# A change to a kernel

A Trainium2 kernel in Tile. Each change is traced through the code before it is run; then its result is given, and at the end why.

## The inputs

From the reference program:

~~~python
D_MODEL = 1024
BATCH = 1
SEQ = 1024
DEPTH = 1
N_META = 16
D_MIX = D_MODEL
EPS = 1e-6
DIFF_HEADS = 4
DIFF_QK_DIM = 64
DIFF_V_DIM = 2 * DIFF_QK_DIM
DIFF_WIDTH = DIFF_HEADS * DIFF_V_DIM
ATTN_BLOCK = 128
REL_BUCKETS = 32
REL_MAX_DIST = 128
HGRN_HEADS = 4
HGRN_EXPAND = 128
HGRN_WIDTH = D_MIX - DIFF_WIDTH
HGRN_HEAD_V = HGRN_WIDTH // HGRN_HEADS
HGRN_KDIM = HGRN_HEADS * HGRN_EXPAND
HGRN_CHUNK = 16
COL_SIZES = [DIFF_HEADS * 2 * DIFF_QK_DIM,
             DIFF_HEADS * 2 * DIFF_QK_DIM,
             DIFF_WIDTH,
             HGRN_KDIM,
             HGRN_KDIM,
             HGRN_WIDTH,
             HGRN_WIDTH]
IN_COLS = sum(COL_SIZES)
SPLITS = [int(s) for s in np.cumsum(COL_SIZES)[:-1]]
D_FF = 2816
CONV_WIDTH = 3
kernel_name = "hymba_diffattn_hgrn2_convffn_layer"
_drawn_inputs = setup_inputs
def setup_inputs(seed: int = 0) -> dict:
    key = jax.random.key(seed)
    ks = jax.random.split(key, 17)
    f32 = jnp.float32
    def nrm(k, shape, s):
        return jax.random.normal(k, shape, f32) * s
    def gain(k, shape):
        return 1.0 + 0.02 * jax.random.normal(k, shape, f32)
    return {
        "x": nrm(ks[0], (BATCH, SEQ, D_MODEL), 1.0),
        "meta_tokens": nrm(ks[1], (N_META, D_MODEL), 1.0),
        "rel_bias_table": nrm(ks[2], (REL_BUCKETS, DIFF_HEADS), 0.5),
        "hgrn_lb_logits": nrm(ks[3], (DEPTH + 1, HGRN_KDIM), 0.1),
        "ln_mix_pre": gain(ks[4], (DEPTH, D_MODEL)),
        "ln_mix_post": gain(ks[5], (DEPTH, D_MODEL)),
        "w_in": nrm(ks[6], (DEPTH, D_MODEL, IN_COLS), D_MODEL ** -0.5),
        "diff_lambda": nrm(ks[7], (DEPTH, 4, DIFF_QK_DIM), 0.1),
        "diff_subln": gain(ks[8], (DEPTH, DIFF_V_DIM)),
        "hgrn_gnorm": gain(ks[9], (DEPTH, HGRN_HEAD_V)),
        "w_out": nrm(ks[10], (DEPTH, D_MIX, D_MODEL), D_MIX ** -0.5),
        "ln_ffn_pre": gain(ks[11], (DEPTH, D_MODEL)),
        "ln_ffn_post": gain(ks[12], (DEPTH, D_MODEL)),
        "w_ffn_up": nrm(ks[13], (DEPTH, D_MODEL, 2 * D_FF), D_MODEL ** -0.5),
        "ffn_conv_w": nrm(ks[14], (DEPTH, CONV_WIDTH, 2 * D_FF), CONV_WIDTH ** -0.5),
        "ffn_conv_b": nrm(ks[15], (DEPTH, 2 * D_FF), 0.01),
        "w_ffn_down": nrm(ks[16], (DEPTH, D_FF, D_MODEL), D_FF ** -0.5),
    }
def setup_inputs(seed=0):
    import zlib
    import numpy as np
    out = dict(_drawn_inputs(seed))
    spreads = {}
    factors = {'ln_mix_post': 3.299,
     'diff_subln': 4.154,
     'hgrn_gnorm': 5.17,
     'ln_ffn_pre': 3.39,
     'ln_ffn_post': 4.999,
     'ffn_conv_b': 6.939}
    for name, (base, spread) in spreads.items():
        noise = np.random.default_rng([zlib.crc32(name.encode()), seed]).standard_normal(out[name].shape)
        drawn = base * np.exp(spread * noise) if base else spread * noise
        out[name] = __import__('jax').numpy.asarray(drawn.astype(out[name].dtype))
    for name, factor in factors.items():
        out[name] = (out[name] * factor).astype(out[name].dtype)
    return out
~~~

## The kernel

This version passes the check below. Parts that the changes do not touch are left out, as marked.

~~~python
import math
from contextlib import ExitStack, nullcontext
import concourse.bass as bass
import concourse.tile as tile
from concourse import mybir
from concourse._compat import with_exitstack
from concourse.masks import make_identity
F32 = mybir.dt.float32
F32R = mybir.dt.float32r
U8 = mybir.dt.uint8
AF = mybir.ActivationFunctionType
ALU = mybir.AluOpType
AX = mybir.AxisListType
PSUM = bass.MemoryType.PSUM
P = 128
META = 16
SEQ = 1024
L = META + SEQ
D = 1024
KD = D // P
DFF = 2816
NF = DFF // P
HEADS = 4
NBLK = 9
EPS = 1e-6
BIG = 9.0e18
NEG = -3.0e38
GROUPS = [(0, 3), (3, 6), (6, 9)]
WN = [258, 256]
C0 = [0, 514]
FA, FH, FO = 840, 800, 740
SUMS = 6
def start(i):
    return 0 if i == 0 else META + P * (i - 1)
def rows(i):
    return META if i == 0 else P
class Ordered:
    def __init__(self, tc, engine, state):
        self.tc, self.engine, self.state = tc, engine, state
    def __getattr__(self, name):
        call = getattr(self.engine, name)
        def issue(*args, **kw):
            ins = call(*args, **kw)
            return self.tc.keep_in_program_order(ins) if self.state["ordered"] else ins
        return issue
def interleave(dense, sides, fill, lead=0):
    sides = list(sides)
    live = True
    def feed(budget):
        nonlocal live
        while live and budget > 0:
            c = next(dense, False)
            if c is False:
                live = False
            elif c is None:
                return
            else:
                budget -= c
    feed(lead)
    while sides:
        for s in list(sides):
            c = next(s, False)
            if c is False:
                sides.remove(s)
                continue
            feed(fill * (c or 1))
    feed(1e12)
@with_exitstack
def layer_kernel(ctx: ExitStack, tc: tile.TileContext, x, meta, table, lbl, gpre, gpost, win,
# ... lines 70 to 72 left out
    V, A = Ordered(tc, nc.vector, state), Ordered(tc, nc.scalar, state)
    G = Ordered(tc, nc.gpsimd, state)
    T, SY = nc.tensor, nc.sync
    def pool(name, bufs, side="left", space=None):
        kw = {"side": side} if space is None else {"space": space}
        cm = tc.tile_pool(name=name, bufs=bufs, reuse_waits="tile", **kw)
        return cm, cm.__enter__()
    def close(*cms):
        for cm in cms:
            cm.__exit__(None, None, None)
    A.preload_act_table_set("natural_log_exp_and_others")
    ctx.enter_context(tc.manual_schedule(engines={mybir.EngineType.PE}))
    c_cm, cp = pool("const", 1)
    w_cm, wp = pool("weights", 1, "right")
    d_cm, dp = pool("scratch", 1, space=bass.MemoryType.DRAM)
    p_cm, pp = pool("ps0", 1, space=PSUM)
    deep = {"ip": 3, "m": 5}
    def const(shape, name, dt=F32):
        return cp.tile(shape, dt, tag=name, name=name)
    ident = const([P, P], "ident")
    make_identity(nc, ident)
    eps = const([P, 1], "eps")
    G.memset(eps, EPS)
    one = const([P, 1], "one")
    G.memset(one, 1.0)
    lb = const([P, HEADS], "lb")
    omlb = const([P, HEADS], "omlb")
    nomlb = const([P, HEADS], "nomlb")
    sub8 = const([P, 1], "sub8")
    gn = const([P, 1], "gn")
    nlam = const([P, 1], "nlam")
    cwt = const([P, 2 * NF, 3], "cwt")
    cbt = const([P, 2 * NF], "cbt")
    m0 = const([P, 2, KD, 2], "m0", F32R)
    hsc = dp.tile([SEQ, D], F32, tag="hsc", name="hsc")
    gsc = dp.tile([DFF, SEQ], F32, tag="gsc", name="gsc")
    tsc = dp.tile([4, DFF // 2, 512], F32, tag="tsc", name="tsc")
    msc = dp.tile([NBLK, P, 2, KD * P], F32, tag="msc", name="msc")
    rsc = dp.tile([HEADS, P * 384], F32, tag="rsc", name="rsc")
    def ps_in(name):
        return pp.tile([P, 512], F32, tag="ip", name=name, bufs=deep["ip"])
    def ps_m(name):
        return pp.tile([P, 512], F32, tag="m", name=name, bufs=deep["m"])
    def ps_s(name):
        return pp.tile([P, 2, 512], F32, tag="S", name=name)
    def split(hi, lo, raw, eng=None, after=None):
        A.copy(hi, raw)
        with nullcontext() if after is None else tc.issue_after(after.ins):
            (eng or G).tensor_tensor(lo, raw, hi.bitcast(F32), op=ALU.subtract)
    def load_split(src, name, where=None, bufs=4):
        raw = wp.tile([P, 512], F32, tag="wr", name=f"wr_{name}", bufs=3)
        hi = (where or wp).tile([P, 512], F32R, tag="wh", name=f"wh_{name}", bufs=bufs)
        lo = (where or wp).tile([P, 512], F32R, tag="wl", name=f"wl_{name}", bufs=bufs)
        last_load.append(SY.dma_start(raw, src))
        split(hi, lo, raw)
        return hi, lo
    def rstd_of(dst, ss, n):
        A.activation(dst, ss, AF.Ln, bias=eps[: dst.shape[0]], scale=1.0 / n)
        A.activation(dst, dst, AF.Exp, scale=-0.5)
    mx_cm, mxp = pool("mix", 1)
    def long_tile(name):
        return mxp.tile([P, 8, WN[0]], F32, tag="X0", name=name).rearrange("p a c -> p (a c)")
    def parts_tile(name):
        return mxp.tile([P, 2, 384], F32R, tag="ms", name=f"ms{name}", bufs=2)
    def parts_store(k, b0, b1, m, off):
        n = b1 - b0
        for l in range(2):
            SY.dma_start(msc[b0:b1, :, l, P * k:P * k + P].rearrange("b p c -> p b c"),
                         m[:, l, off:off + P * n].bitcast(F32).rearrange("p (b c) -> p b c", c=P))
    ws_cm, wsp = pool("wdsums", 6)
    at_cm, atp = pool("at", 1)
    ahi = atp.tile([P, KD, L], F32R, tag="ahi", name="ahi")
    alo = atp.tile([P, KD, L], F32R, tag="alo", name="alo")
    last_load = []
    at_p_cm, ap_ = pool("attn", 1, "right")
    z_cm, zp = pool("pre", 2, "right")
    def load_m(m, name, where=None, bufs=4):
        return [load_split(win[m][:, 512 * c: 512 * (c + 1)], f"{name}_{c}", where, bufs) for c in range(2)]
    def proj_group(g, parts, name, evac):
        b0, b1 = GROUPS[g]
        t0, t1 = start(b0), start(b1 - 1) + P
        n = t1 - t0
        pt = ps_in(f"pi_{name}_{g}")
        for k in range(KD):
            yield from proj_step(pt[:, :n], parts, k, t0, t1, lambda: evac(g, b0, b1, t0, t1, pt[:, :n]))
    def proj_step(pt, parts, k, t0, t1, evac):
        cost = max(115.0, 0.42 * (t1 - t0))
        hi, lo = parts[k // 4]
        s = slice(P * (k % 4), P * (k % 4 + 1))
        T.matmul(pt, hi[:, s], ahi[:, k, t0:t1], start=(k == 0), stop=False)
        yield cost
        T.matmul(pt, hi[:, s], alo[:, k, t0:t1], start=False, stop=False)
        yield cost
        T.matmul(pt, lo[:, s], ahi[:, k, t0:t1], start=False, stop=(k == KD - 1))
        if k == KD - 1:
            evac()
        yield cost
    gb = zp.tile([P, D], F32, tag="gb", name="gb", bufs=1)
    ones = zp.tile([P, 384], F32, tag="rb", name="ones", bufs=1)[:1, :P]
    G.memset(ones, 1.0)
    xts, xss = {}, {}
    def spare_tile(tag):
        return mxp.tile([P, 8, WN[0]], F32, tag=tag, name=f"{tag}_in").rearrange("p a c -> p (a c)")
    def load_x(i, where=None):
        xts[i] = zp.tile([P, D], F32, tag="xt", name=f"xt{i}", bufs=3) if where is None else where
        SY.dma_start(xts[i][: rows(i)], meta if i == 0 else x[P * (i - 1): P * i, :])
    def pre_stat(i):
        r = rows(i)
        xss[i] = zp.tile([P, D], F32, tag="xs", name=f"xs{i}", bufs=3)
        ss = zp.tile([P, 1], F32, tag="ss", name=f"ss{i}", bufs=3)
        A.activation(xss[i][:r], xts[i][:r], AF.Square, accum_out=ss[:r])
        rstd_of(ss[:r], ss[:r], D)
        return ss
    def pre_scale(i, half, ss):
        r = rows(i)
        cs = slice(512 * half, 512 * half + 512)
        V.scalar_tensor_tensor(xss[i][:r, cs], xts[i][:r, cs], ss[:r], gb[:r, cs], ALU.mult, ALU.mult)
    def pre_turn(i, half, pt):
        r = rows(i)
        for j in range(4):
            k = 4 * half + j
            T.transpose(pt[:, j * r:(j + 1) * r], xss[i][:r, P * k: P * (k + 1)], ident[:r, :r])
        pv = pt[:, : 4 * r].rearrange("p (k t) -> p k t", k=4)
        return pv, slice(4 * half, 4 * half + 4), slice(start(i), start(i) + r)
    def pre_hi(pv, ks, s):
        return A.copy(ahi[:, ks, s], pv)
    def pre_lo(pv, ks, s):
        return V.tensor_tensor(alo[:, ks, s], pv, ahi[:, ks, s].bitcast(F32), op=ALU.subtract)
    def pre_block(i):
        with tc.issue_after(last_hi.ins):
            ss = pre_stat(i)
        for half in range(2):
            pre_scale(i, half, ss)
        outs = [pre_turn(i, half, ps_m(f"px{i}_{half}")) for half in range(2)]
        for out_ in outs:
            pre_hi(*out_)
        for out_ in outs:
            pre_lo(*out_)
        yield
    def smalls():
        lg = zp.tile([P, 2, HEADS], F32, tag="lg", name="lg", bufs=1)
# ... lines 214 to 219 left out
        lmx = zp.tile([P, HEADS], F32, tag="lmx", name="lmx", bufs=1)
# ... lines 221 to 229 left out
    def lam_terms():
        lv = zp.tile([P, 4, 64], F32, tag="lv", name="lv", bufs=1)
        SY.dma_start(lv, lamv.to_broadcast([P, 256]))
        le = zp.tile([P, 2], F32, tag="le", name="le", bufs=1)
        for l in range(2):
            V.tensor_tensor(lv[:, 2 * l], lv[:, 2 * l], lv[:, 2 * l + 1], op=ALU.mult)
            V.reduce_sum(le[:, l:l + 1], lv[:, 2 * l], axis=AX.X)
        A.activation(le, le, AF.Exp)
        V.tensor_tensor(nlam, le[:, 1:2], le[:, 0:1], op=ALU.subtract)
        V.tensor_scalar(nlam, nlam, -(0.8 - 0.6 * math.exp(0.0)), None, ALU.add)
    def bias_tables():
        oh = zp.tile([32, 384], F32, tag="oh", name="oh", bufs=1)
        SY.dma_start(oh, onehot)
        tb = zp.tile([32, HEADS], F32, tag="tb", name="tb", bufs=1)
        SY.dma_start(tb, table)
        tbb = zp.tile([32, HEADS, P], F32, tag="tbb", name="tbb", bufs=1)
        V.tensor_copy(tbb, tb.rearrange("b (h o) -> b h o", o=1).to_broadcast([32, HEADS, P]))
        for h in range(HEADS):
            pt = ps_m(f"pb{h}")
            T.matmul(pt[:, :384], tbb[:, h], oh, start=True, stop=True)
            rb = zp.tile([P, 384], F32, tag="rb", name=f"rb{h}", bufs=1)
# ... lines 251 to 255 left out
    def to_nat(dst, srcT, b0, b1, name):
        pt = ps_m(f"pn_{name}")
        j0 = max(b0, 1)
        off = start(j0) - start(b0)
        n = b1 - j0
        if b0 == 0:
            T.transpose(pt[:, 256:384], srcT[:, :P], ident)
        for j in range(n):
            T.transpose(pt[:, P * j: P * (j + 1)], srcT[:, off + P * j: off + P * (j + 1)], ident)
        if b0 == 0:
            A.copy(dst[:META, 0], pt[:META, 256:384])
        A.copy(dst[:, j0:b1], pt[:, : P * n].rearrange("p (j c) -> p j c", c=P))
    def sigmoid(dst, e, src):
        A.activation(e, src, AF.Exp, scale=-1.0)
        V.tensor_scalar(e, e, BIG, None, ALU.min)
        A.activation(e, e, AF.Ln, bias=one)
        A.activation(dst, e, AF.Exp, scale=-1.0)
# ... lines 273 to 275 left out
    def carried():
        tails = list(carry)
        carry.clear()
        return tails
    def hgrn_in(h):
        t = {
            "f": hp.tile([P, L], F32, tag="f", name=f"f{h}"),
            "kr": hp.tile([P, L], F32, tag="kr", name=f"kr{h}"),
            "vn": hp.tile([P, NBLK, P], F32, tag="vn", name=f"vn{h}"),
# ... lines 285 to 288 left out
        def ev_f(g, b0, b1, t0, t1, pt):
            fs = t["f"][:, t0:t1]
            sigmoid(fs, t["kr"][:, t0:t1], pt)
            A.activation(t["kr"][:, t0:t1], fs, AF.Identity, bias=omlb[:, h:h + 1], scale=nomlb[:, h:h + 1])
            A.activation(fs, fs, AF.Identity, bias=lb[:, h:h + 1], scale=omlb[:, h:h + 1])
        def ev_q(g, b0, b1, t0, t1, pt):
            A.mul(t["q"][:, t0:t1], pt, 128 ** -0.5)
        def ev_i(g, b0, b1, t0, t1, pt):
            ht = hp.tile([P, 384], F32, tag="ht", name=f"ht{h}_{g}", bufs=3)
            A.copy(ht[:, : t1 - t0], pt)
            late.append((t["vn"], ht, b0, b1, f"vh{h}_{g}"))
        def ev_g(g, b0, b1, t0, t1, pt):
            if g == 0:
                t["gate"] = hp.tile([P, L], F32, tag="gate", name=f"gate{h}")
            s = hp.tile([P, 384], F32, tag="sg", name=f"sg{h}_{g}")[:, : t1 - t0]
            sigmoid(s, s, pt)
            V.tensor_tensor(t["gate"][:, t0:t1], pt, s, op=ALU.mult)
        return t, [(16 + h, f"hf{h}", ev_f), (12 + h, f"hq{h}", ev_q), (20 + h, f"hi{h}", ev_i), (24 + h, f"hg{h}", ev_g)]
    def flush():
        while late:
            to_nat(*late.pop(0))
    def hgrn_head(t, done=None):
        h, f, kr, vn = t["h"], t["f"], t["kr"], t["vn"]
        big = range(1, NBLK)
        t1 = hp.tile([P, L // 2], F32, tag="tt", name=f"tt{h}")
        t2 = hp.tile([P, 384], F32, tag="ht", name=f"t2{h}", bufs=3)[:, : L // 4]
        tree = [f, t1, t2]
        a32 = hp.tile([P, 384], F32, tag="sg", name=f"a32{h}")[:, :256].rearrange("p (n c) -> p n c", n=8)
        def q(t0, t1_):
            return t["q"][:, t0:t1_]
        def halve(src, dst):
            pr = src.rearrange("p (b two) -> p b two", two=2)
            halved[0] = G.tensor_tensor(dst, pr[:, :, 0], pr[:, :, 1], op=ALU.mult)
        halve(f, t1)
        halve(t1, t2)
        def diag():
            pt = ps_m(f"pd{h}")
            for b in big:
                for g in range(4):
                    r0 = start(b) + 32 * g
                    T.matmul(pt[32 * g:32 * g + 32, 32 * (b - 1):32 * b], kr[:, r0:r0 + 32], q(r0, r0 + 32), start=True, stop=True)
            T.matmul(pt[:META, 256:272], kr[:, :META], q(0, META), start=True, stop=True)
            V.tensor_tensor(q(0, L), q(0, L), f, op=ALU.mult)
            V.tensor_tensor(a32, pt[:, :256].rearrange("p (n c) -> p n c", n=8),
                            ident32.rearrange("p (o c) -> p o c", o=1).to_broadcast([P, 8, 32]), op=ALU.mult)
            V.tensor_tensor(am[:META, 8, :META], pt[:META, 256:272], ident32[:META, :META], op=ALU.mult)
# ... lines 335 to 392 left out
        def chain(g):
# ... lines 394 to 396 left out
            kn = hp.tile([P, 3, P], F32, tag="ht", name=f"kn{nm}", bufs=3)
# ... lines 398 to 406 left out
            for c in range(nn):
                b = b0 + c
                ns = hp.tile([P, P], F32, tag="st", name=f"st{nm}_{c}", bufs=5)
# ... lines 410 to 415 left out
            po = ps_s(f"po{nm}")[:, 0]
            for c, b in enumerate(blks):
                vs = slice(c * P, (c + 1) * P)
                T.matmul(po[:, vs], am[:, b - 1 if b else 8], vn[:, b], start=True, stop=(b == 0))
                if b:
                    T.matmul(po[:, vs], q(start(b), start(b) + P), states[b], start=False, stop=True)
            on, ss = norm_tiles(nm)
            for c in range(3):
                A.activation(on[:, c], po[:, c * P:(c + 1) * P], AF.Square, accum_out=ss[:, c:c + 1])
            t0, t9 = start(b0), start(b1 - 1) + P
            tail = normed(4 + h, b0, po[:, : 3 * P].rearrange("p (n c) -> p n c", n=3), on, ss, P, 3, gn, nm, q(t0, t9), t["gate"][:, t0:t9])
            next(tail)
            yield
            if b1 == NBLK and done is None:
                carry.append(tail)
                return
            yield from tail
            if done is not None:
                done.update(blks)
# ... lines 435 to 443 left out
    def norm_tiles(nm):
        return (hp.tile([P, 3, P], F32, tag="on", name=f"on{nm}", bufs=2),
                hp.tile([P, 8], F32, tag="nss", name=f"nss{nm}", bufs=2))
    def normed(k, b0, src, on, ss, C, n, gain, nm, raw=None, gate=None):
# ... lines 448 to 456 left out
        W = start(b0 + n - 1) + rows(b0 + n - 1) - start(b0)
# ... lines 458 to 463 left out
        else:
            V.scalar_tensor_tensor(raw, pt[:, :W], gain, gate, ALU.mult, ALU.mult)
        def halves(hi, lo, cols):
            A.copy(hi, raw[:, cols])
            V.tensor_tensor(lo, raw[:, cols], hi.bitcast(F32), op=ALU.subtract)
        if b0 == 0:
            halves(m0[:, 0, k], m0[:, 1, k], slice(META - 2, META))
        first = max(b0, 1)
        if b0 + n > first:
            w = P * (b0 + n - first)
            m = parts_tile(nm)
            halves(m[:, 0, :w], m[:, 1, :w], slice(W - w, W))
            parts_store(k, first, b0 + n, m, 0)
        yield 1
    kl = [ap_.tile([P, L], F32R, tag=f"kl{m}", name=f"kl{m}") for m in range(2)]
    for m in range(2):
        G.memset(kl[m][64 * (1 - m): 64 * (2 - m)].bitcast(F32), 0.0)
    az = [ap_.tile([P, P], F32, tag=f"az{m}", name=f"az{m}") for m in range(2)]
    for m in range(2):
        G.memset(az[m], 0.0)
    def attn_in(h):
        qs = [ap_.tile([P, L], F32R, tag=f"q{m}", name=f"q{m}_{h}") for m in range(2)]
        ks = [ap_.tile([P, L], F32R, tag=f"k{m}", name=f"k{m}_{h}") for m in range(2)]
        vn = ap_.tile([P, NBLK, P], F32, tag="avn", name=f"avn{h}")
        G.memset(vn[:, 0], 0.0)
        rr = ap_.tile([P, 256], F32, tag="rr", name=f"rr{h}")
        own = [slice(0, 64), slice(64, 128)]
        oth = [slice(64, 128), slice(0, 64)]
        def ev_q(g, b0, b1, t0, t1, pt):
            for m in range(2):
                A.mul(qs[m][own[m], t0:t1], pt[own[m]], 0.125)
            for m in range(2):
                V.scalar_tensor_tensor(qs[m][oth[m], t0:t1], pt[own[m]], 0.125, qs[m][own[m], t0:t1].bitcast(F32), ALU.mult, ALU.subtract)
        def ev_k(g, b0, b1, t0, t1, pt):
            for m in range(2):
                A.copy(ks[m][own[m], t0:t1], pt[own[m]])
            for m in range(2):
                V.tensor_tensor(kl[m][own[m], t0:t1], pt[own[m]], ks[m][own[m], t0:t1].bitcast(F32), op=ALU.subtract)
            for m in range(2):
                A.copy(ks[m][oth[m], t0:t1], ks[m][own[m], t0:t1].bitcast(F32))
        def ev_v(g, b0, b1, t0, t1, pt):
            vt = ap_.tile([P, 384], F32, tag="vt", name=f"vt{h}_{g}", bufs=1)
            A.copy(vt[:, : t1 - t0], pt)
            late.append((vn, vt, b0, b1, f"va{h}_{g}"))
        return (qs, ks, vn, rr), [(h, f"dq{h}", ev_q), (4 + h, f"dk{h}", ev_k), (8 + h, f"dv{h}", ev_v)]
    def attn(h, tens):
# ... lines 510 to 512 left out
        def scores(i):
            r = rows(i)
            q0 = start(i)
            W = q0 + r
            nm = f"{h}_{i}"
            pb = ap_.tile([P, 2, L], F32, tag="pb", name=f"pb{nm}", bufs=2)
            st = ap_.tile([P, 12], F32, tag="st", name=f"ast{nm}", bufs=3)
# ... lines 520 to 522 left out
            def qk_mm(dst, m, c0, n):
                T.matmul(dst, qs[m][:, q0:q0 + P], ks[m][:, c0:c0 + n], start=True, stop=False)
                T.matmul(dst, qs[m][:, q0:q0 + P], kl[m][:, c0:c0 + n], start=False, stop=True)
            nmx, sm, rc = st[:r, 0:2], st[:r, 2:4], st[:r, 4:5]
            if W <= 512:
                S = ps_s(f"S{nm}")
# ... lines 529 to 535 left out
            else:
                for m in range(2):
                    S = ps_s(f"S{nm}_{m}")
# ... lines 539 to 547 left out
                    else:
                        E = ps_m(f"E{nm}_{m}")
# ... lines 550 to 565 left out
        def values(i):
            r = rows(i)
            q0 = start(i)
            W = q0 + r
# ... lines 570 to 573 left out
            for pi, blks in enumerate(pieces):
                pt = ps_m(f"pt{nm}_{pi}")
                at = ap_.tile([P, len(blks) if pi == 2 else 4, P], F32, tag=f"at{pi // 2}", name=f"at{nm}_{pi}", bufs=2 - pi // 2)
# ... lines 577 to 589 left out
        def apply(i):
            r = rows(i)
            q0 = start(i)
            W = q0 + r
# ... lines 594 to 631 left out
    def dense(tiles, preload=None):
        parts = preload
        for idx, (m, name, evac) in enumerate(tiles):
            if parts is None:
                parts = load_m(m, name)
            nxt = load_m(tiles[idx + 1][0], tiles[idx + 1][1]) if idx + 1 < len(tiles) else None
            for g in range(3):
                for step, c in enumerate(proj_group(g, parts, name, evac)):
                    if step == 14:
                        flush()
                    yield c
            parts = nxt
    t_a, tiles = attn_in(0)
    grow = zp.tile([P, D], F32, tag="xt", name="grow", bufs=3)[:1]
# ... lines 646 to 650 left out
    def raw_tile(j, c):
        if 2 * j + c < 3 or (j, c) == (1, 0):
            return wp.tile([P, 512], F32, tag="wr", name=f"wr_{tiles[j][1]}_{c}", bufs=3)
        n = 2 * j + c - 3
        return spare[0][:, 512 * n: 512 * (n + 1)]
    raws, parts = {}, [[None, None] for _ in range(3)]
    def load_raw(j, c):
        raws[j, c] = raw_tile(j, c)
        SY.dma_start(raws[j, c], win[tiles[j][0]][:, 512 * c: 512 * (c + 1)])
# ... lines 660 to 667 left out
    def weights(j, c):
        hi = wp.tile([P, 512], F32R, tag="wh", name=f"wh_{tiles[j][1]}_{c}", bufs=4)
        lo = wp.tile([P, 512], F32R, tag="wl", name=f"wl_{tiles[j][1]}_{c}", bufs=4)
        (G.tensor_copy if j else A.copy)(hi, raws[j, c])
        G.tensor_tensor(lo, raws[j, c], hi.bitcast(F32), op=ALU.subtract)
        parts[j][c] = hi, lo
# ... lines 674 to 677 left out
    for half in range(2):
# ... lines 679 to 689 left out
    def turn(i, half):
        turned[i, half] = pre_turn(i, half, banks0[i][half])
    for i in (1, 2):
        for half in range(2):
            pre_scale(i, half, stat[i])
    pre_scale(0, 1, stat[0])
    for i, half in ((0, 0), (1, 0), (1, 1), (2, 0), (2, 1), (0, 1)):
# ... lines 697 to 713 left out
    for half in range(2):
        pre_scale(3, half, stat[3])
    third = [ap_.tile([P, 4, 512], F32R, tag="pb", name=f"w3{c}", bufs=2) for c in range(2)]
    def far_block(i):
        ss = pre_stat(i)
        A.mul(xss[i], xts[i], ss)
        for half in range(2):
            cs = slice(512 * half, 512 * half + 512)
            G.tensor_tensor(xss[i][:, cs], xss[i][:, cs], gb[:, cs], op=ALU.mult)
    far_block(4)
    def third_hi(c):
        V.tensor_copy(third[c][:, 0], raws[2, c])
        parts[2][c] = third[c][:, 0], third[c][:, 1]
    def third_lo(c):
        G.tensor_tensor(third[c][:, 1], raws[2, c], third[c][:, 0].bitcast(F32), op=ALU.subtract)
    third_hi(0)
    class Kinds:
        def __init__(self, j, g, bank):
            self.j, self.g = j, g
            self.t0, self.t1 = start(GROUPS[g][0]), start(GROUPS[g][1] - 1) + P
            self.pt = bank(f"pi_{tiles[j][1]}_{g}")[:, : self.t1 - self.t0]
        def part(self, half, w, a, first=False, last=False):
            for k in range(4 * half, 4 * half + 4):
                T.matmul(self.pt, parts[self.j][half][w][:, P * (k % 4): P * (k % 4 + 1)], a[:, k, self.t0:self.t1],
                         start=bool(first and k == 0), stop=bool(last and k == KD - 1))
        def out(self):
            tiles[self.j][2](self.g, *GROUPS[self.g], self.t0, self.t1, self.pt)
    def block(i):
        outs = [pre_turn(i, half, ps_m(f"px{i}_{half}")) for half in range(2)]
        his = [pre_hi(*out_) for out_ in outs]
        los = [pre_lo(*out_) for out_ in outs]
        return his[-1], los[-1]
# ... lines 746 to 766 left out
    for half in range(2):
        dv.part(half, 0, ahi, not half)
    dq.out()
    for half in range(2):
# ... lines 771 to 775 left out
    for half in range(2):
# ... lines 777 to 779 left out
    for half in range(2):
        dq.part(half, 0, alo)
    for half in range(2):
# ... lines 783 to 785 left out
    def head0(g):
        for j, (m, name, evac) in enumerate(tiles):
            if (j, g) == (0, 1):
                continue
            for step, c in enumerate(proj_group(g, parts[j], name, evac)):
                if step == 8:
                    flush()
                yield c
    def pre_blocks(bs):
        for i in bs:
            yield from pre_block(i)
    interleave(head0(1), [pre_blocks([6, 7, 8])], 2400, 0)
    with tc.issue_after(last_lo.ins):
# ... lines 799 to 805 left out
    mask = hp.tile([P, 5, 16], U8, tag="mask", name="mask")
    SY.dma_start(mask, masks)
    ident32 = hp.tile([P, 32], F32, tag="ident32", name="ident32")
    V.tensor_reduce(ident32, ident.rearrange("p (g j) -> p j g", g=4), axis=AX.X, op=ALU.add)
    am = hp.tile([P, NBLK, P], F32, tag="am", name="am")
# ... lines 811 to 817 left out
    close(at_cm)
    wo_cm, wop = pool("wo", 7)
    y_cm, yp = pool("y0", 1)
    ml_cm, mlp = pool("mixload", 1)
    y0 = yp.tile([P, NBLK, 512], F32, tag="y0", name="y0")
    ssy = yp.tile([P, NBLK, 4], F32, tag="ssy", name="ssy")
    gpo0 = yp.tile([P, 512], F32, tag="gpo0", name="gpo0")
    def load_wo(n):
        res = []
        for k in range(KD):
            raw = wp.tile([P, 512], F32, tag="wr", name=f"wor{n}_{k}", bufs=3)
            last_load.append(SY.dma_start(raw, wout[P * k: P * (k + 1), 512 * n: 512 * (n + 1)]))
            if n == 0 and k < 2:
                hi = wp.tile([P, 512], F32R, tag="wh", name=f"woh{n}_{k}", bufs=4)
                lo = wp.tile([P, 512], F32R, tag="wl", name=f"wol{n}_{k}", bufs=4)
            elif k < 5 if n == 0 else k > 5:
                hi, lo = (wsp.tile([P, 512], F32R, tag="wd", name=f"wo{x}{n}_{k}") for x in "hl")
            else:
                hi = wop.tile([P, 512], F32R, tag="woh", name=f"woh{n}_{k}")
                lo = wop.tile([P, 512], F32R, tag="wol", name=f"wol{n}_{k}")
            if k % 2 or (n == 0 and k):
                split(hi, lo, raw, V)
            else:
# ... lines 841 to 843 left out
    def tok(i):
        return (2, 14) if i == 0 else (P, start(i))
    def out_part(m, py, wo, ks, first, last):
        r = m.shape[-1]
        for k in ks:
            hi, lo = wo[k]
            mh, ml = m[:, 0, k], m[:, 1, k]
            T.matmul(py[:r], mh, hi, start=(first and k == ks[0]), stop=False)
            yield 216
            T.matmul(py[:r], mh, lo, start=False, stop=False)
            yield 216
            T.matmul(py[:r], ml, hi, start=False, stop=(last and k == ks[-1]))
            yield 216
    SLOTS = (("X1", "X2", "mp", "X1", "X2", "mp", "X1", "X2"), ("mp", "X1", "X2", "mp", "X1", "X2", "X1", "mp"))
    def block_tile(n, i):
        tag = SLOTS[n][i - 1]
        if tag == "mp":
            return mlp.tile([P, 2, KD, P], F32R, tag="mp", name=f"mp{n}_{i}")
        t = mxp.tile([P, 8, WN[0]], F32R, tag=tag, name=f"mp{n}_{i}")
        return t.rearrange("p a c -> p (a c)")[:, : 2 * KD * P].rearrange("p (l k t) -> p l k t", l=2, k=KD)
    def block_load(m, i, k0, k1):
        SY.dma_start(m[:, :, k0:k1].bitcast(F32).rearrange("p l k t -> p l (k t)"), msc[i][:, :, P * k0:P * k1])
    def first_load(i):
        blocks[i] = block_tile(0, i)
        block_load(blocks[i], i, 0, 4)
        block_load(blocks[i], i, 4, 7)
    def second_load(i):
        blocks[i] = block_tile(1, i)
        block_load(blocks[i], i, 0, 4)
        block_load(blocks[i], i, 4, 7 if i == 1 else 8)
    blocks = {}
    first_load(1)
    first_load(2)
    wo0 = load_wo(0)
    wo0_loaded = last_load[-1]
    SY.dma_start(gpo0, gpost[:, :512].to_broadcast([P, 512]))
    def y0_gain(p):
        r = tok(p)[0]
        return G.tensor_tensor(y0[:r, p], y0[:r, p], gpo0[:r], op=ALU.mult)
    def out_last(p):
        r = tok(p)[0]
        py = ps_b(f"pz{p}")
        m = m0[:, :, KD - 1:] if p == 0 else k7(p)
        for _ in out_part(m, py, wo0[KD - 1:], range(1), True, True):
            pass
        V.tensor_tensor(y0[:r, p], y0[:r, p], py[:r], op=ALU.add)
        junk = qp.tile([P, 512], F32, tag="junk", name=f"jz{p}", bufs=1)
        A.activation(junk[:r], y0[:r, p], AF.Square, accum_out=ssy[:r, p, 0:1])
        A.activation(ssy[:r, p, 0:1], ssy[:r, p, 0:1], AF.Identity, bias=eps[:r], scale=1.0 / D)
        if p < 3:
            y0_gain(p)
    def out_first():
        pys = {}
        steps = [(1, 0), (2, 0), (1, 1), (2, 1), (1, 2), (2, 2)] + [(i, c) for i in range(3, NBLK) for c in range(3)]
        KS = (range(0, 2), range(2, 4), range(4, 7))
        for i, c in steps:
            if c == 0:
                pys[i] = ps_s(f"py0_{i}")[:, 0] if i < 3 else ps_in(f"py0_{i}")
                if 2 < i + 1 < NBLK:
                    first_load(i + 1)
                elif i == NBLK - 1:
                    second_load(1)
            yield from out_part(blocks[i], pys[i], wo0, KS[c], c == 0, c == 2)
            if c == 2:
                A.copy(y0[:, i], pys.pop(i))
            if i == 4 and c == 2:
                py = ps_in("py0_0")
                yield from out_part(m0, py, wo0, range(7), True, True)
                A.copy(y0[:2, 0], py[:2])
    interleave(out_first(), [hgrn_head(t_h, set())] + carried(), FO, 4200)
    close(h_cm, at_p_cm, p_cm)
    p_cm, pp = pool("ps3", 8, space=PSUM)
    def ps_b(name):
        return pp.tile([P, 512], F32, tag="b", name=name)
    sw_cm, swp = pool("sums", 1, "right")
    e_cm, ep = pool("early", 1, "right")
    b_cm, bp = pool("p2b", 1, "right")
    a_cms, at2 = [], []
    for p in (1, 0):
        a_cm, a2p = pool(f"a2_{p}", 1, "right")
        a_cms.append(a_cm)
        at2.append(a2p.tile([P, KD, 2 * WN[p]], F32, tag=f"at2_{p}", name=f"at2_{p}"))
# ... lines 926 to 928 left out
    def load_raw4(ft):
        raws.clear()
        for nm, m, c in (("11", ft, 0), ("22", ft + NF, 1), ("21", ft + NF, 0), ("12", ft, 1)):
            raws[nm] = swp.tile([P, 512], F32, tag="ra", name=f"ra{ft}_{nm}", bufs=5)
            with tc.issue_after(wo0_loaded.ins):
                SY.dma_start(raws[nm], wup[m][:, 512 * c: 512 * (c + 1)])
    def w_sum(nm, a, b, op):
        sums[nm] = wp.tile([P, 512], F32, tag="wr", name=f"ws{nm}", bufs=3)
        G.tensor_tensor(sums[nm], a, b, op=op)
        return sums[nm]
    def prep(q):
# ... lines 940 to 959 left out
        hi = where.tile([P, 512], F32R, tag="wh", name=f"uh{q}", bufs=4)
        lo = where.tile([P, 512], F32R, tag="wl", name=f"ul{q}", bufs=4)
        split(hi, lo, src, G if j % 2 == 0 and j else V)
        made[q] = (hi, lo)
    plain = {}
    def prep_plain():
        load_raw4(0)
        for j, nm in enumerate(("11", "12", "21", "22")):
            where = swp if j % 2 else wp
            hi = where.tile([P, 512], F32R, tag="wh", name=f"uh{nm}", bufs=4)
            lo = where.tile([P, 512], F32R, tag="wl", name=f"ul{nm}", bufs=4)
            split(hi, lo, raws[nm], G, halved[0])
            plain[nm] = (hi, lo)
    prep_plain()
    wo = load_wo(1)
    m7 = ep.tile([P, 8, 2, P], F32R, tag="e1", name="m7")
    for i in range(1, NBLK):
        SY.dma_start(m7[:, i - 1].bitcast(F32), msc[i][:, :, P * (KD - 1):])
    gpo = qp.tile([P, 512], F32, tag="gpo", name="gpo", bufs=1)
    SY.dma_start(gpo, gpost[:, 512:].to_broadcast([P, 512]))
    gfb = qp.tile([P, D], F32, tag="gfb", name="gfb", bufs=1)
    SY.dma_start(gfb, gfpre.to_broadcast([P, D]))
    a2t = {}
    xhs = {}
    def load_xh(i):
        r = tok(i)[0]
        if i:
            xhs[i] = qp.tile([P, D], F32, tag="xh", name=f"xh{i}")
        else:
            xhs[i] = ep.tile([P, D], F32, tag="e0", name="xh0")
        SY.dma_start(xhs[i][:r], meta[14:16, :] if i == 0 else x[P * (i - 1): P * i, :])
    def post(i, py):
        r, t0 = tok(i)
        xh = xhs.pop(i)
        if i % 2:
            a2 = long_tile(f"a2_{i}")[:, :D]
        elif i == 0:
            a2 = xh
        else:
            a2 = bp.tile([P, D], F32, tag="a2", name=f"a2_{i}", bufs=1)
        tmp = qp.tile([P, 512], F32, tag="tmp", name=f"tmp{i}", bufs=1)
        junk = qp.tile([P, 512], F32, tag="junk", name=f"junk{i}", bufs=1)
        s1, s2 = ssy[:r, i, 1:2], ssy[:r, i, 2:3]
        A.activation(junk[:r], py[:r], AF.Square, accum_out=s1)
        V.tensor_tensor(tmp[:r], py[:r], gpo[:r], op=ALU.mult)
        A.activation(s1, s1, AF.Ln, bias=ssy[:r, i, 0:1], scale=1.0 / D)
        A.activation(s1, s1, AF.Exp, scale=-0.5)
        V.scalar_tensor_tensor(xh[:r, :512], y0[:r, i], s1, xh[:r, :512], ALU.mult, ALU.add)
        V.scalar_tensor_tensor(xh[:r, 512:], tmp[:r], s1, xh[:r, 512:], ALU.mult, ALU.add)
        if i:
            SY.dma_start(hsc[P * (i - 1): P * i, :], xh)
        if i:
            A.activation(a2[:r], xh[:r], AF.Square, accum_out=s2)
        else:
            s3 = ssy[:r, i, 3:4]
            for half, s_ in ((0, s2), (1, s3)):
                A.activation(py[:r], xh[:r, 512 * half:512 * half + 512], AF.Square, accum_out=s_)
            V.tensor_tensor(s2, s2, s3, op=ALU.add)
        rstd_of(s2, s2, D)
        V.scalar_tensor_tensor(a2[:r], xh[:r], s2, gfb[:r], ALU.mult, ALU.mult)
        a2t[i] = a2
    def trans(i):
        r, t0 = tok(i)
        a2 = a2t.pop(i)
        cs = slice(t0 - 14, t0 - 14 + r)
        for half in range(2):
            pt = ps_b(f"pa2_{i}_{half}")
# ... lines 1027 to 1029 left out
            pv = pt[:, : 4 * r].rearrange("p (k t) -> p k t", k=4)
            ks = slice(4 * half, 4 * half + 4)
            for p in range(2):
                lo_, hi_ = max(cs.start, C0[p]), min(cs.stop, C0[p] + 2 * WN[p])
                if lo_ < hi_:
                    A.copy(
                        at2[p][:, ks, lo_ - C0[p]:hi_ - C0[p]], pv[:, :, lo_ - cs.start:hi_ - cs.start])
    tt = [[None] * 8 for _ in range(2)]
    def t_tiles(p, j, where, tag):
        if len(tag) == 1:
            both = where.tile([P, 8, WN[p]], F32R, tag=tag[0], name=f"t{p}_{j}")
            return both[:, 0:4], both[:, 4:8]
        both = where.tile([P, 8, int(tag[1])], F32R, tag=tag[0], name=f"t{p}_{j}")
        return both[:, 0:4, : WN[p]], both[:, 4:8, : WN[p]]
    def t_split(p, j, src, where, *tag):
        hi, lo = t_tiles(p, j, where, tag)
        A.copy(hi, src)
        V.tensor_tensor(lo, src, hi.bitcast(F32), op=ALU.subtract)
        tt[p][j] = (hi, lo)
    def quarter(p, j):
        n = WN[p]
        a, c = {0: (0, 0), 7: (0, n), 4: (4, 0), 6: (4, n)}[j]
        return at2[p][:, a:a + 4, c:c + n]
    def t_sums(p, where, last):
        b11, b12, b21, b22 = (quarter(p, j) for j in (0, 7, 4, 6))
        V.tensor_tensor(b11, b12, b11, op=ALU.subtract)
        V.tensor_tensor(b12, b22, b12, op=ALU.subtract)
        V.tensor_tensor(b22, b22, b11, op=ALU.subtract)
        t_split(p, 1, b22, where, f"t{p}_1")
        t_split(p, 2, b11, where, f"t{p}_2")
        t_split(p, 3, b12, where, f"t{p}_3")
        V.tensor_tensor(b21, b21, b22, op=ALU.subtract)
        t_split(p, 5, b21, *last)
    def run(*args):
        for _ in out_part(*args):
            pass
    def k7(i):
        return m7[:, i - 1:i].rearrange("p b l t -> p l b t")
    for i in range(1, NBLK):
        py = ps_b(f"py1_{i}")
# ... lines 1070 to 1074 left out
        if i + 1 < NBLK:
            second_load(i + 1)
            load_xh(i + 1)
        run(blocks[i], py, wo, range(4), True, False)
        if i == 3:
            trans(1)
        if i == 4:
            trans(0)
        if i > 3:
            trans(i - 2)
        run(blocks[i], py, wo, range(4, 7 if i == 1 else 8), False, i > 1)
        if i == 1:
            pm = ps_b("py1_0")
            run(m0, pm, wo, range(KD), True, True)
            for p in range(3):
                out_last(p)
            run(k7(1), py, wo[KD - 1:], range(1), False, True)
            post(1, py)
            post(0, pm)
            for p in (3, 4):
                out_last(p)
            continue
        post(i, py)
        if i == 5:
            t_split(0, 0, quarter(0, 0), ep, "e0")
            t_split(0, 4, quarter(0, 4), ep, "e1")
        if i == 7:
            t_split(0, 7, quarter(0, 7), mxp, "X2", WN[0])
# ... lines 1103 to 1110 left out
    def outputs(ft, p):
        return [xup.tile([P, 2 * WN[0]], F32, tag=t, name=f"{t}{ft}_{p}") for t in ("ug", "uu")]
    def conv(ft, p, side, u):
        m = ft + NF * side
        w = 2 * WN[p] - 2
        c = cv.tile([P, 514], F32, tag=f"c{side}", name=f"c{side}_{ft}_{p}", bufs=2 if side else 3)[:, :w]
        A.activation(c, u[:, 2:2 + w], AF.Identity, bias=cbt[:, m:m + 1], scale=cwt[:, m, 2:3])
        V.scalar_tensor_tensor(c, u[:, 1:1 + w], cwt[:, m, 1:2], c, ALU.mult, ALU.add)
        V.scalar_tensor_tensor(c, u[:, 0:w], cwt[:, m, 0:1], c, ALU.mult, ALU.add)
        return c
    def gated(ft, p, ug, uu):
        cg = conv(ft, p, 0, ug)
        A.activation(cg, cg, AF.Gelu_apprx_tanh)
        cu = conv(ft, p, 1, uu)
        G.tensor_tensor(cg, cg, cu, op=ALU.mult)
        SY.dma_start(gsc[P * ft: P * (ft + 1), C0[p]:C0[p] + 2 * WN[p] - 2], cg)
    def plain_unit(p, bank):
        n = WN[p]
        us = outputs(0, p)
        for col in range(2):
            for side in range(2):
                pt = bank(f"pq{p}_{col}{side}")[:, :n]
                for kh in range(2):
                    hi, lo = plain[f"{side + 1}{kh + 1}"]
                    th, tl = tt[p][(0, 4, 7, 6)[2 * col + kh]]
                    for k in range(4):
                        s = slice(P * k, P * (k + 1))
                        T.matmul(pt, hi[:, s], th[:, k], start=(kh + k == 0), stop=False)
                        T.matmul(pt, hi[:, s], tl[:, k], start=False, stop=False)
                        T.matmul(pt, lo[:, s], th[:, k], start=False, stop=(kh == 1 and k == 3))
                A.copy(us[side][:, col * n:(col + 1) * n], pt)
                yield
        gated(0, p, *us)
        yield
    def unit(ft, p, bank):
# ... lines 1146 to 1148 left out
        x1, u2, u3 = (xup.tile([P, WN[0]], F32, tag=t, name=f"{t}_{nm}")[:, :n] for t in ("x1", "u2", "u3"))
        def mm(j, pt, first):
            hi, lo = made[7 * ft + j]
            th, tl = tt[p][j]
            for k in range(4):
                s = slice(P * k, P * (k + 1))
                T.matmul(pt, hi[:, s], th[:, k], start=(first and k == 0), stop=False, skip_group_check=True)
                T.matmul(pt, hi[:, s], tl[:, k], start=False, stop=False, skip_group_check=True)
                T.matmul(pt, lo[:, s], th[:, k], start=False, stop=(k == 3), skip_group_check=True)
# ... lines 1158 to 1169 left out
        V.tensor_tensor(u3, pb, x1, op=ALU.add)
# ... lines 1171 to 1187 left out
    for _ in range(3):
# ... lines 1189 to 1206 left out
    def down_sums():
        for k in range(NF // 2):
            b = {}
            for nm, kk, half in (("11", k, 0), ("12", k, 1), ("22", k + NF // 2, 1), ("21", k + NF // 2, 0)):
                b[nm] = dn.tile([P, 512], F32, tag="gk", name=f"wd{nm}_{k}")
                SY.dma_start(b[nm], wdown[P * kk: P * (kk + 1), 512 * half: 512 * (half + 1)])
            yield
            for j, d, p_, q_ in ((0, "11", "12", "11"), (2, "12", "22", "12"), (1, "22", "22", "11"), (3, "21", "21", "22")):
                V.tensor_tensor(b[d], b[p_], b[q_], op=ALU.subtract)
                SY.dma_start(tsc[j][P * k: P * (k + 1)], b[d])
                yield
# ... lines 1218 to 1232 left out
    NH, TAIL = NF // 2, 3
    ORDER = (1, 2, 5, 6, 3, 7, 4)
    keep = {nm: fp.tile([P, NH, 512], F32, tag=nm, name=nm) for nm in ("ga", "gb", "gc", "gs")}
    c11 = fp.tile([P, 4, 512], F32, tag="c11", name="c11")
    x5 = fp.tile([P, 4, 512], F32, tag="x5", name="x5")
    gfo = fp.tile([P, D], F32, tag="gfo", name="gfo")
    ssd = fp.tile([P, 8, 2], F32, tag="ssd", name="ssd")
    x1 = ep.tile([P, 4, 512], F32, tag="e0", name="x1")
    u2 = ep.tile([P, 4, 512], F32, tag="e1", name="u2")
    SY.dma_start(gfo, gfpost.to_broadcast([P, D]))
    def g_src(k, half):
        return gsc[P * k: P * (k + 1), 512 * half: 512 * (half + 1)]
    def g_in(k, half, nm):
        t = dn.tile([P, 512], F32, tag="gk", name=f"gi{nm}_{k}")
        SY.dma_start(t, g_src(k, half))
        return t
    def w_in(pr, k):
        t = swp.tile([P, 512], F32, tag="ra", name=f"wi{pr}_{k}", bufs=5)
        if pr in (5, 6, 7, 4):
            SY.dma_start(t, tsc[(5, 6, 7, 4).index(pr)][P * k: P * (k + 1)])
        else:
            kk, half = {1: (k, 0), 2: (k + NH, 0), 3: (k + NH, 1)}[pr]
            SY.dma_start(t, wdown[P * kk: P * (kk + 1), 512 * half: 512 * (half + 1)])
        return t
    def sums5(k):
        SY.dma_start(keep["gc"][:, k], g_src(k, 1))
        b = g_in(k + NH, 1, "5")
        V.tensor_tensor(keep["gs"][:, k], keep["gc"][:, k], b, op=ALU.add)
        SY.dma_start(keep["ga"][:, k], g_src(k, 0))
    def operands(pr, k):
# ... lines 1263 to 1283 left out
        gh = dn.tile([P, 512], F32R, tag="gh", name=f"gh{nm}")
        gl = dn.tile([P, 512], F32R, tag="gl", name=f"gl{nm}")
        split(gh, gl, a, V)
        wh = wp.tile([P, 512], F32R, tag="wh", name=f"wh{nm}", bufs=4)
        wl = wp.tile([P, 512], F32R, tag="wl", name=f"wl{nm}", bufs=4)
# ... lines 1289 to 1295 left out
    def ahead(i):
        if i < len(steps):
            with tc.high_priority() if i == 0 else nullcontext():
                ready[i] = operands(*steps[i])
        for k in early.get(i, []):
            sums5(k)
    banks = {}
    def mms(i, m):
        pr, k = steps[i]
        gh, gl, wh, wl = ready[i]
        s = slice(P * m, P * (m + 1))
        py = banks[pr][m]
        T.matmul(py, gh[:, s], wh, start=(k == 0 and pr not in (3, 7)), stop=False, skip_group_check=True)
        T.matmul(py, gh[:, s], wl, start=False, stop=False, skip_group_check=True)
        T.matmul(py, gl[:, s], wh, start=False, stop=(k == NH - 1), skip_group_check=True)
    hhs = {}
    def squares(src, m, c):
        sq = fp.tile([P, 512], F32, tag="sq", name=f"sq{m}_{c}")
        A.activation(sq, src, AF.Square, accum_out=ssd[:, m, c:c + 1])
    def rstd(m, c):
        s_ = ssd[:, m, c:c + 1]
        A.activation(s_, s_, AF.Ln, bias=ssd[:, m, 1 - c:2 - c], scale=1.0 / D)
        A.activation(s_, s_, AF.Exp, scale=-0.5)
        return s_
    def as_bias(m, c):
        s_ = ssd[:, m, c:c + 1]
        A.activation(s_, s_, AF.Identity, bias=eps, scale=1.0 / D)
    def evac(pr, m, py):
# ... lines 1324 to 1334 left out
        elif pr == 3:
# ... lines 1336 to 1339 left out
            hh = fp.tile([P, D], F32, tag="hh", name=f"hh{m}", bufs=2)
# ... lines 1341 to 1366 left out
    LOOK = 3
    for i in range(LOOK):
        ahead(i)
    for i, (pr, k) in enumerate(steps):
        ahead(i + LOOK)
        if k == 0:
# ... lines 1373 to 1375 left out
            if pr == 4:
                hh4 = fp.tile([P, 4, D], F32, tag="gs", name="hh4")
# ... lines 1378 to 1391 left out
_NAMES = ["x", "meta", "table", "lbl", "gpre", "gpost", "win", "lamv", "subln", "gnorm", "wout",
# ... lines 1393 to 1395 left out
    def c(a):
        return np.ascontiguousarray(a)
# ... lines 1398 to 1431 left out
def kernel(**inputs):
# ... lines 1433 to 1438 left out
    for name in _NAMES:
        a = arrays[name]
        feed[f"in_{name}_dram"] = a
        args.append(nc.dram_tensor(f"in_{name}_dram", a.shape, mybir.dt.from_np(a.dtype), kind="ExternalInput").ap())
    args.append(nc.dram_tensor("out_0_dram", (SEQ, D), F32, kind="ExternalOutput").ap())
# ... lines 1444 to 1448 left out
~~~

## The check

Each version is built for the chip and then run in the instruction-level simulator with its race detector on. The run must end, and the outputs must be finite and agree with the reference within bounds. A version can fail by a data race, a semaphore race, a deadlock, NaN or inf, wrong values, a read of memory that it has not written, or a refusal by the build. The simulator fills memory that was never written with NaN and refuses most reads of bytes that still belong to an earlier tile. Tile gives a tile its slot at its first write; tiles of one tag take their slots in the order in which the code first writes them, while other ready work may be reordered; a deadlock over slots is found when the kernel is built.

## Change 1, to the kernel above

~~~diff
--- before.py
+++ after.py
@@ -103,7 +103,9 @@
     nlam = const([P, 1], "nlam")
     cwt = const([P, 2 * NF, 3], "cwt")
     cbt = const([P, 2 * NF], "cbt")
-    m0 = const([P, 2, KD, 2], "m0", F32R)
+    m0 = const([P, 46], "m0", F32R)
+    G.memset(m0.bitcast(F32), 0.0)
+    m0_7 = const([P, 2, 1, 2], "m0_7", F32R)
     hsc = dp.tile([SEQ, D], F32, tag="hsc", name="hsc")
     gsc = dp.tile([DFF, SEQ], F32, tag="gsc", name="gsc")
     tsc = dp.tile([4, DFF // 2, 512], F32, tag="tsc", name="tsc")
@@ -467,7 +469,8 @@
             A.copy(hi, raw[:, cols])
             V.tensor_tensor(lo, raw[:, cols], hi.bitcast(F32), op=ALU.subtract)
         if b0 == 0:
-            halves(m0[:, 0, k], m0[:, 1, k], slice(META - 2, META))
+            hl = [m0_7[:, l, 0] if k == KD - 1 else m0[:, 32 * l + 2 * k:32 * l + 2 * k + 2] for l in range(2)]
+            halves(hl[0], hl[1], slice(META - 2, META))
         first = max(b0, 1)
         if b0 + n > first:
             w = P * (b0 + n - first)
@@ -854,6 +857,15 @@
             yield 216
             T.matmul(py[:r], ml, hi, start=False, stop=(last and k == ks[-1]))
             yield 216
+    def meta_part(py, wo, first=True):
+        for k in range(KD - 1):
+            hi, lo = wo[k]
+            both = [(34, hi), (2, lo)]
+            if k == KD - 2:
+                both.reverse()
+            for i, (r, w) in enumerate(both):
+                T.matmul(py[:r], m0[:, 2 * k:2 * k + r], w, start=(first and k == 0 and i == 0), stop=(r == 34 and k == KD - 2))
+                yield 216
     SLOTS = (("X1", "X2", "mp", "X1", "X2", "mp", "X1", "X2"), ("mp", "X1", "X2", "mp", "X1", "X2", "X1", "mp"))
     def block_tile(n, i):
         tag = SLOTS[n][i - 1]
@@ -883,7 +895,7 @@
     def out_last(p):
         r = tok(p)[0]
         py = ps_b(f"pz{p}")
-        m = m0[:, :, KD - 1:] if p == 0 else k7(p)
+        m = m0_7 if p == 0 else k7(p)
         for _ in out_part(m, py, wo0[KD - 1:], range(1), True, True):
             pass
         V.tensor_tensor(y0[:r, p], y0[:r, p], py[:r], op=ALU.add)
@@ -908,8 +920,11 @@
                 A.copy(y0[:, i], pys.pop(i))
             if i == 4 and c == 2:
                 py = ps_in("py0_0")
-                yield from out_part(m0, py, wo0, range(7), True, True)
+                yield from meta_part(py, wo0)
+                part = ap_.tile([P, L], F32, tag="q0", name="part")[:2, :512]
                 A.copy(y0[:2, 0], py[:2])
+                A.copy(part, py[32:34])
+                G.tensor_tensor(y0[:2, 0], y0[:2, 0], part, op=ALU.add)
     interleave(out_first(), [hgrn_head(t_h, set())] + carried(), FO, 4200)
     close(h_cm, at_p_cm, p_cm)
     p_cm, pp = pool("ps3", 8, space=PSUM)
@@ -986,9 +1001,10 @@
         if i:
             xhs[i] = qp.tile([P, D], F32, tag="xh", name=f"xh{i}")
         else:
-            xhs[i] = ep.tile([P, D], F32, tag="e0", name="xh0")
+            both = ep.tile([P, D + 512], F32, tag="e0", name="xh0")
+            xhs[i], xhs["sum"] = both[:, :D], both[:, D:]
         SY.dma_start(xhs[i][:r], meta[14:16, :] if i == 0 else x[P * (i - 1): P * i, :])
-    def post(i, py):
+    def post(i, py, free=None):
         r, t0 = tok(i)
         xh = xhs.pop(i)
         if i % 2:
@@ -1013,7 +1029,7 @@
         else:
             s3 = ssy[:r, i, 3:4]
             for half, s_ in ((0, s2), (1, s3)):
-                A.activation(py[:r], xh[:r, 512 * half:512 * half + 512], AF.Square, accum_out=s_)
+                A.activation(free[:r], xh[:r, 512 * half:512 * half + 512], AF.Square, accum_out=s_)
             V.tensor_tensor(s2, s2, s3, op=ALU.add)
         rstd_of(s2, s2, D)
         V.scalar_tensor_tensor(a2[:r], xh[:r], s2, gfb[:r], ALU.mult, ALU.mult)
@@ -1085,12 +1101,17 @@
         run(blocks[i], py, wo, range(4, 7 if i == 1 else 8), False, i > 1)
         if i == 1:
             pm = ps_b("py1_0")
-            run(m0, pm, wo, range(KD), True, True)
+            run(m0_7, pm, wo[KD - 1:], range(1), True, False)
+            for _ in meta_part(pm, wo, False):
+                pass
+            ysum = xhs.pop("sum")
+            A.copy(ysum[:2], pm[32:34])
+            V.tensor_tensor(ysum[:2], pm[:2], ysum[:2], op=ALU.add)
             for p in range(3):
                 out_last(p)
             run(k7(1), py, wo[KD - 1:], range(1), False, True)
             post(1, py)
-            post(0, pm)
+            post(0, ysum, pm)
             for p in (3, 4):
                 out_last(p)
             continue
~~~

### Trace

1. Diff inventory.
- `m0` becomes a const tile `[P, 46]` F32R, zeroed by GpSimd; new const `m0_7` is `[P, 2, 1, 2]`.
- `normed`: for `b0 == 0` the halves go to `m0_7[:, l, 0]` (k = 7) or `m0[:, 32*l+2*k : +2]`.
- New `meta_part(py, wo, first)`: stationary widths 34 and 2 for k = 0..6.
- `out_last(0)` takes `m0_7`.
- `out_first`: `meta_part(py, wo0)`, a scratch `part` under `ap_` tag `q0`, and a GpSimd add into `y0[:2, 0]`.
- `load_xh(0)`: the `e0` tile widens to D + 512 and gives `xhs["sum"]`.
- `post` gains `free`, the bank used as junk output for the meta rows.
- Second half: `pm` gets the `m0_7` part, then `meta_part(pm, wo, False)`, then a sum into `ysum`.

2. Layout of `m0`. For k = 0, hi is in columns 0:2 and lo in 32:34. For k = 3 they are 6:8 and 38:40; for k = 6 they are 12:14 and 44:46. Nothing overlaps, and columns 14:32 keep the zero of `G.memset(m0.bitcast(F32), 0.0)`. The slice `m0[:, 2*k:2*k+34]` for k = 6 is 12:46, exactly the tile's end. Its columns 0 and 1 are hi(k), and columns 32 and 33 are lo(k). Output partitions 0:2 therefore get hi·W and 32:34 get lo·W, while 2:32 get unused products. The arithmetic is right.

3. Are all `m0` columns written before use? The k = 0 slice 0:34 touches hi of k = 0..6, the zeros and lo of 0. The first `meta_part` runs after i = 4. Head 7 is still in work, and it writes `m0_7`, not `m0`. The carried tail is its head's last group, so its `b0 == 0` group was already written. The memset before the halves is a tracked write-after-write. The middle of `normed` is left out, but the printed writes cover these columns.

4. First `meta_part`, `py0_0`. At k = 0, i = 0 the operand is (34, hi) with start=True. The zero region is the bank times the quadrants written: ⌈34/32⌉ = 2 quadrants, partitions 0..63. Next comes (2, lo) on `py[:2]`, start=False, which accumulates. A middle trip, k = 3, adds to both. At k = 6 the order is reversed: (2, lo) first, then (34, hi) with stop=True. Rows 0:2 and 32:34 are both sums from a clean start, and W covers all of hi and lo for k < 7. This use is sound.

5. Its evacuation. `A.copy(part, py[32:34])` starts at PSUM partition 32 and writes SBUF partition 0. The existing `A.copy(ks[m][oth[m]...], ks[m][own[m]...])` likewise moves between start partitions on ScalarE. `G.tensor_tensor(y0[:2, 0], y0[:2, 0], part)` has only SBUF operands, legal for GpSimd. `part` is `[P, L]` F32, the size of `q0_h`, and `ap_` closes only after the interleave. Attention's last readers of `q0` are tracked by the tile release. No fault is found here.

6. `e0` width. 1536 words are 6144 bytes. The same tag later holds `[P, 8, 258]`, 2064 words, so the slot does not grow. `ysum` is written by `A.copy(ysum[:2], pm[32:34])` before the add reads it. The load call is in left-out lines, but no printed line between `meta_part` and the pop makes the name, so it must come earlier. The add has one PSUM input, `pm[:2]`, and one SBUF input, which is legal on VectorE.

7. `post(0, ysum, pm)`. `py` is read as SBUF by Square and by the `gpo` multiply, both over `[:2]` and 512 columns. `free[:r]` writes `pm[:2]` after both evacuating reads, and Tile orders that. For i = 1, `free` stays None, but the `else` branch is only for i = 0. This closes.

8. Second use, `pm = ps_b("py1_0")`. The first matmul is `run(m0_7, pm, wo[KD - 1:], range(1), True, False)`. `r = m.shape[-1]` is 2, so `py[:2]` is written with start=True. The Trainium skill's PSUM page says that such a matmul clears bits only over the 2 KiB bank times the quadrants it writes. Here that is ⌈2/32⌉ = 1 quadrant, partitions 0..31.
Then two more matmuls write `pm[:2]` with start=False. No instruction so far has touched partitions 32..63 of this tile.

9. Next is `meta_part(pm, wo, False)`. `start=(first and ...)` is False for every trip. At k = 0, i = 0, 34 partitions are written with start=False. Rows 0:2 add to the `m0_7` product, as wanted. For rows 32:34, who cleared the bits? No line on `pm` did. The page says the bits belong to physical PSUM, and that a matmul without `first_mm` adds where a bit is set.

10. What is the bit state there? Pool `ps3` opens 8 banks after `close(h_cm, at_p_cm, p_cm)`, over all of the old pool's banks: 2 `ip`, and the rest `m` and `S`. Those banks held projections and output groups over all 128 partitions and hundreds of columns, such as `py0_i` written as `py[:128, :512]`. Each such write sets the bits of quadrant 1 and leaves data. ScalarE and VectorE reads do not clear them. Tile orders slot reuse but does not clear bits. Quadrant 1 of `pm`'s bank therefore still has set bits and old partial results, at least over the columns last written.

11. Does a later line repair it? k = 1..6 only add further. `A.copy(ysum[:2], pm[32:34])` reads lo·W plus the leftover, and `V.tensor_tensor(ysum[:2], pm[:2], ysum[:2], op=ALU.add)` puts the leftover in the result. `out_last(0)` uses another bank. The leftover is finite, being old matmul output, with ordinary magnitude rather than the tiny size of a lo term.

12. Reach of the error. `ysum` enters `xh[:r, 512:]` for the two meta rows and, through `s1` and `s2`, their normalisation. `trans(0)` puts them in columns 0:2 of `at2`, which the width-3 convolution reads for output tokens 0 and 1. Those tokens get wrong up-projections.

13. Weighing. The fault is on every schedule: quadrant 1 is accumulated into without a clear. Values stay finite, so wrong values are expected. A refusal of the accumulation as a read of an earlier tile's bytes is the nearest alternative, and a group check is a smaller one. The first-half use, layout, scratch and `e0` sharing hold. The forecast is wrong values, from the leftovers in `pm[32:34]`.

Verdict before the run: it gives wrong values (chance of passing: 8 in 100).

### Result

The version read memory that it had not written, or went out of bounds.

~~~text
RuntimeError: Attempt to read data for psum tensor py1_0_7002 (id: 399) accessed memory that's potentially conflicting with
  - pl3_7_6631 (line 117, id: 382)
  - ss3_1_6785 (line 117, id: 394)
~~~

## Trying a fix

Steps 8 to 10 found it: in `py1_0`, `meta_part(pm, wo, False)` adds into rows 32:34 that no start cleared. The message names the earlier owners, `pl3_7` and `ss3_1`, both from line 117, the return of `ps_m`. A 34-row start must come first.

~~~diff
--- before.py
+++ after.py
@@ -1102,6 +1102,8 @@
         if i == 1:
             pm = ps_b("py1_0")
-            run(m0_7, pm, wo[KD - 1:], range(1), True, False)
-            for _ in meta_part(pm, wo, False):
+            metas = meta_part(pm, wo)
+            next(metas)
+            run(m0_7, pm, wo[KD - 1:], range(1), False, False)
+            for _ in metas:
                 pass
             ysum = xhs.pop("sum")
~~~

`next(metas)` issues the 34-row matmul of k = 0 with start=True, which clears both quadrants. The three `m0_7` matmuls then add to rows 0:2, and the remaining 13 of the 14 `meta_part` matmuls end with the 34-row stop. The first use already runs this pattern. No tile or space is added, and the sums keep all their terms. The remaining risk is a later fault, such as in the `ysum` lines, that the refusal hid. Chance of passing: 88 in 100.

The patched version passed the check.

The run confirms that a 34-row `start=True` first lets `py1_0` pass to the end with its values in bounds; the patched version was not run on a chip. The patch cures the fault: the `m0_7` product now adds after the first matmul, and no part of the change is given up. `first` stays in `meta_part`, though no printed call now passes it as False.

## Why change 1 failed

By the Trainium skill's PSUM page, a start matmul clears bits only on the quadrants it writes, and a later one without the flag adds where a bit is set. In the check such an addition rests on bytes that the tile must already own. Before the change, `run(m0, pm, wo, range(KD), True, True)` gave every matmul the same two rows, so its start covered them all. On a chip, stale data would enter `ysum` silently wherever the bits of quadrant 1 were still set.

The trace in hindsight. Steps 8 to 11 found the cause. Step 13 went wrong: it ranked "values stay finite, so wrong values are expected" first and called "a read of an earlier tile's bytes" only the nearest alternative. The check's text states that the simulator refuses such a read, and the trace had itself found that `py1_0` had not overwritten quadrant 1 (step 8) and that the bank held the old pool's data (step 10). That pair gives a refusal before any value is compared; wrong values are what a chip would be expected to show. Step 9 is also incomplete: it asks only about rows 32:34, while rows 2:32 are added to as well without having been written by the start matmul. The message does not say which rows the refused read touched.

Step 10's example is loose: it names `py0_i` outputs, while the message names `pl3_7` and `ss3_1`, so which tiles last lay there was not derived. Step 12's reach of the error was never tested, since the failing run stopped earlier. Its last sentence is also inexact: the wrong up-projections would be those of the two meta columns, and tokens 0 and 1 would get wrong convolution outputs from them.

To carry over. When an accumulation group's matmuls have different output heights, check that every partition to which a matmul without `start=True` adds was written by the group once a `start=True` matmul had cleared its quadrant (the write of that start counts), or, on a chip, was set to zero first; a start that only reaches the same 32-partition quadrant is not enough. If one was not and the bank had an earlier tile, expect this simulator to refuse the read before any wrong value is compared.
